# A change to a kernel

A Trainium2 kernel in raw Bass. Each change is traced through the code before it is run; then its result is given, and at the end why.

## The inputs

From the reference program:

~~~python
D_MODEL = 1024
BATCH = 1
SEQ = 256
DEPTH = 1
N_MEM = 256
GRID_W = 64
EPS = 1e-6
ATT_HEADS = 8
ATT_KV_HEADS = 2
ATT_HEAD_DIM = 64
ATT_Q_DIM = ATT_HEADS * ATT_HEAD_DIM
ATT_KV_DIM = ATT_KV_HEADS * ATT_HEAD_DIM
ATT_BLOCK = 128
ROPE_THETA = 10000.0
ROPE_PAIRS_PER_AXIS = ATT_HEAD_DIM // 4
HG_HEADS = 4
HG_HEAD_K = 128
HG_HEAD_V = 128
HG_KEY_DIM = HG_HEADS * HG_HEAD_K
HG_VAL_DIM = HG_HEADS * HG_HEAD_V
HG_CHUNK = 32
MIX_WIDTH = ATT_Q_DIM + HG_VAL_DIM
IN_SPLITS = (ATT_Q_DIM, ATT_KV_DIM, ATT_KV_DIM, HG_KEY_DIM, HG_KEY_DIM, HG_KEY_DIM, HG_VAL_DIM, HG_VAL_DIM)
N_IN = ATT_Q_DIM + 2 * ATT_KV_DIM + 3 * HG_KEY_DIM + 2 * HG_VAL_DIM
X_HEADS = 4
X_HEAD_DIM = D_MODEL // X_HEADS
D_FF = 2816
CONV_W = 3
CHUNK = 64
Q_BLOCK = 128
RMS_EPS = 1e-6
MAX_STREAM_OFFSET_CHUNKS = 512
DA_HEADS = 8
DA_HEAD_DIM = 64
DA_QK_WIDTH = DA_HEADS * 2 * DA_HEAD_DIM
DA_V_DIM = 2 * DA_HEAD_DIM
DA_V_WIDTH = DA_HEADS * DA_V_DIM
MLA_HEADS = 8
MLA_Q_RANK = 384
MLA_KV_RANK = 256
def setup_inputs(seed=0):
    out = dict(first_inputs(seed))
    for name, value in second_inputs(seed + 1).items():
        if name != "x":
            out[name + "_2"] = value
    return out
def setup_inputs(seed=0):
    import zlib
    import numpy as np
    out = dict(_drawn_inputs(seed))
    spreads = {}
    factors = {'q_norm_g': 8.0,
     'k_norm_g': 6.89,
     'conv_b': 3.45,
     'lambda_q1_2': 64.0,
     'lambda_k1_2': 5.265,
     'lambda_q2_2': 36.04,
     'lambda_k2_2': 27.048,
     'da_subln_2': 13.831,
     'q_a_norm_2': 8.0,
     'kv_a_norm_2': 4.694,
     'ln_ffn_post_2': 2.782}
    for name, (base, spread) in spreads.items():
        noise = np.random.default_rng([zlib.crc32(name.encode()), seed]).standard_normal(out[name].shape)
        drawn = base * np.exp(spread * noise) if base else spread * noise
        out[name] = jnp.asarray(drawn.astype(out[name].dtype))
    for name, factor in factors.items():
        out[name] = (out[name] * factor).astype(out[name].dtype)
    return out
~~~

## The kernel

This version passes the check below. Parts that the changes do not touch are left out, as marked.

~~~python
from contextlib import ExitStack
import numpy as np
import concourse.bass as bass
from concourse import mybir
F32 = mybir.dt.float32
F32R = mybir.dt.float32r
BF16 = mybir.dt.bfloat16
I32 = mybir.dt.int32
ALU = mybir.AluOpType
ACT = mybir.ActivationFunctionType
AX = mybir.AxisListType
P = 128
S = 256
D = 1024
KT = D // P
R = S // P
# ... lines 17 to 26 left out
DA_HEADS, DA_DIM = 8, 64
MLA_HEADS, MLA_NOPE, MLA_ROPE = 8, 128, 64
MLA_QK = MLA_NOPE + MLA_ROPE
# ... lines 30 to 38 left out
C_IDENT = 0
# ... lines 40 to 78 left out
class Banks:
# ... lines 80 to 83 left out
        self.at = {}
    def take(self, pe, key, bank, readers=1):
        if self.releases[bank]:
            pe.wait_ge(self.emptied[bank], self.releases[bank])
        self.uses[bank] += 1
        self.releases[bank] += readers
        self.at[key] = (bank, self.uses[bank], self.releases[bank])
    def full(self, key):
        bank, use, _ = self.at[key]
        return self.filled[bank], use
    def empty_but_last(self, key):
        bank, _, done = self.at[key]
        return self.emptied[bank], done - 1
    def empty(self, key):
        bank, _, done = self.at[key]
        return self.emptied[bank], done
    def fill(self, key):
        return self.filled[self.at[key][0]]
    def release(self, key):
        return self.emptied[self.at[key][0]]
def build(nc, a, out):
    ctx = ExitStack()
    with ctx:
# ... lines 107 to 115 left out
        B, B_AT = [], []
# ... lines 117 to 131 left out
        probs = sb("probs", [P, 4, R * S])
        probsT = sb("probsT", [P, 2, 2 * S])
# ... lines 134 to 136 left out
        ident = cst[:, C_IDENT:C_IDENT + P]
# ... lines 138 to 146 left out
        def pair(T, at=0, k=KT, n=S):
# ... lines 148 to 169 left out
        qa, oa = v3(B[1], 0, R, D), v3(B[1], 0, R, D)
# ... lines 171 to 174 left out
        siga, sigb = v3(B[5], 0, R, D), v3(B[6], 0, R, D)
        merged, y_a = siga, v3(B[1], 0, R, D)
        qaT, vb = v3(B[7], 0, KT, S), v3(B[7], 0, R, D)
        kaT, qrT = v3(B[8], 0, KT, S), v3(B[8], 0, 4, S)
        lat_sq = B[9]
        qr, krT = v3(B[9], 0, R, 512), v3(B[9], 6 * S, 2, S)
# ... lines 181 to 197 left out
        bank = [ctx.enter_context(nc.psum_tensor(f"ps{i}", [P, 512], F32)) for i in range(8)]
        G, M = [0, 1, 2, 3], [4, 5, 6, 7]
        banks = Banks([sem(f"filled{i}") for i in range(8)], [sem(f"emptied{i}") for i in range(8)])
# ... lines 201 to 209 left out
        smax = {n: stat(R * u) for n, u in units_of.items()}
        ssum = {n: stat(R * u) for n, u in units_of.items()}
        lb_e, lb, lb_left, lb_max = stat(16), stat(8), stat(8), stat(8)
        lam_dot, lam_e, lam, lam_inv = stat(2), stat(2), stat(1), stat(R * DA_HEADS)
# ... lines 214 to 228 left out
        ROPE2 = {n: 2 * (1 + max(i for i, o in enumerate(ROPE2_ORDER) if o[0] == n)) for n in ("kr", "qa", "ka", "qr")}
# ... lines 230 to 241 left out
        at = COL_CONVB - P
# ... lines 243 to 252 left out
        def s(name):
            if name not in named:
                named[name] = sem(name)
            return named[name]
# ... lines 257 to 337 left out
        pieces, pieces_of = [], {}
# ... lines 339 to 412 left out
        def _(pe):
# ... lines 414 to 447 left out
            def gemm_rows(name, T, part=None, readers=1):
# ... lines 449 to 451 left out
                keys = [f"{name}.{r}" for r in range(R)]
# ... lines 453 to 522 left out
            def turn(key, src, tiles, b, readers):
                banks.take(pe, key, b, readers)
                for j, k in enumerate(tiles):
                    for r in range(R):
                        mm = pe.transpose(bank[b][:, j * S + r * P:j * S + (r + 1) * P],
                                          src[:, r, k * P:(k + 1) * P], ident)
                mm.then_inc(banks.fill(key), 1)
# ... lines 530 to 616 left out
            def attend(name, units, ready, scores, values, spans, fill=(), v_every=1, at_once=1):
                turned = [u for u in range(units) if (u + 1) % v_every == 0]
                for step in range(units + 2):
                    if step < units and step % at_once == 0:
                        if step == 0:
                            ready()
                        keys = [f"{name}.s{u}" for u in range(step, step + at_once)]
                        for u, key in enumerate(keys, step):
                            banks.take(pe, key, M[u % 2], R)
                        done = scores(step, [bank[banks.at[key][0]] for key in keys])
                        for key, mm in zip(keys, done):
                            mm.then_inc(banks.fill(key), 1)
                    if step >= 1 and step - 1 in turned:
                        u = step - 1
                        pe.wait_ge(s(f"{name}_probs"), turned.index(u) + 1)
                        key = f"{name}.t{u}"
                        banks.take(pe, key, M[2])
                        for kt in range(2):
                            for r in range(R):
                                if kt * P < spans[r]:
                                    mm = pe.transpose(
                                        bank[M[2]][:, kt * S + r * P:kt * S + (r + 1) * P],
                                        probs[:, u % 4, r * S + kt * P:r * S + (kt + 1) * P], ident)
                        mm.then_inc(banks.fill(key), 1)
                    if step >= 2 and step - 2 in turned:
                        u = step - 2
                        n = turned.index(u)
                        pe.wait_ge(*banks.empty(f"{name}.t{u}"))
                        key = f"{name}.o{u}"
                        banks.take(pe, key, M[3])
                        mm = values(u, bank[M[3]], probsT[:, n % 2, :])
                        mm.then_inc(banks.fill(key), 1)
                    if step < len(fill):
                        f, args = fill[step]
                        f(*args)
                    reached[f"{name}.{step}"] = piece_at[0]
# ... lines 653 to 673 left out
            attend("att1", ATT_HEADS, ready1, by_rows(scores1, (S, S)), values1, (S, S),
                   fill=[(cols_half, ("xkv1", memT, 0)), (cols_half, ("xkv1", memT, 1)),
# ... lines 676 to 707 left out
            def ffn(f, T, before, before_T, before_held, norm):
# ... lines 709 to 715 left out
                for it in range(2):
                    for r in range(R):
                        pe.wait_ge(*banks.empty(f"f{f}.in{it}.{r}"))
                    for j in range(2):
# ... lines 720 to 727 left out
                        mm.then_inc(banks.fill(key), 1)
                def up(i):
                    for j in range(2):
# ... lines 731 to 733 left out
                        for c in range(2):
# ... lines 735 to 738 left out
                            if c == 1:
                                mm.then_inc(banks.fill(key), 1)
# ... lines 741 to 768 left out
                def last_down(r, turned=lambda: None):
# ... lines 770 to 772 left out
                    for c in range(2):
# ... lines 774 to 778 left out
                        mm.then_inc(banks.fill(key), 1)
# ... lines 780 to 818 left out
            def turn_rope(name, src, done):
                pe.wait_ge(s("rope2"), done)
                for m in range(4):
                    turn(f"{name}T.{m}", src, [2 * m, 2 * m + 1], M[m], 1)
            gemm_rows("va0", hT2)
            turn_rope("qa", qa, ROPE2["qa"])
            gemm_rows("va1", hT2)
            turn_rope("ka", ka, ROPE2["ka"])
            def masked(o, lo, hi):
                blocks = o.rearrange("p (a n) -> p a n", n=P // 2)[:, 1:8:6, :]
                return pe.matmul(blocks, mask_rows[lo:hi, 0:P],
                                 mask_rows[lo:hi, P:2 * P].rearrange("p (a n) -> p a n", a=2),
                                 start=False, stop=True, skip_group_check=True)
            def ready_da():
                pe.wait_ge(s("mask_ready"), 1)
                for n in ("qaT", "kaT"):
                    for m in range(4):
                        pe.wait_ge(*banks.empty(f"{n}.{m}"))
# ... lines 837 to 857 stand in the diff
                if key == "uq0.0":
                    uq_ready()
                m, w = next_piece(name)
                banks.take(pe, key, next_g())
                for j in range(2):
                    o = bank[banks.at[key][0]][:, j * S:(j + 1) * S]
                    for i in range(Q_RANK // P):
                        mm = products(o, [t[:, i, j] for t in w], [t[:, i, :] for t in cqT],
                                      i == 0, i == Q_RANK // P - 1)
                mm.then_inc(banks.fill(key), 1)
# ... lines 868 to 872 left out
            def uq_rope(c, r):
# ... lines 874 to 883 left out
                mm.then_inc(banks.fill(key), 1)
                if r == 1:
                    piece_used(m, mm, key)
            def ukv_k(i):
                m, w = next_piece("ukv")
                for b in range(2):
# ... lines 890 to 896 left out
                    mm.then_inc(banks.fill(key), 1)
                piece_used(m, mm, key)
            def ukv_v(c):
                m, w = next_piece("ukv")
                for r in range(R):
                    key = f"ukv.v{c}{r}"
                    banks.take(pe, key, next_g())
# ... lines 904 to 906 left out
                    mm.then_inc(banks.fill(key), 1)
                piece_used(m, mm, key)
            gates_by_piece = [(n, (q, q + 1)) for n in ("ga0", "ga1", "gb0", "gb1") for q in range(4)]
            def gate_pieces(count):
                for _ in range(count):
                    n, part = gates_by_piece.pop(0)
                    gemm_rows(n, hT2, part)
            def run(*work):
                for f, *args in work:
                    f(*args)
            def turn_oa(part):
                pe.wait_ge(s("oa_rows"), R * (part + 1))
                for m in (2 * part, 2 * part + 1):
# ... lines 920 to 939 stand in the diff
                    pe.wait_ge(*banks.empty(k))
            def scores_mla(h, os):
                o = os[0]
                for r, n in enumerate((P, S)):
                    q = slice(r * P, (r + 1) * P)
                    pe.matmul(o[:, r * S:r * S + n], qnT[:, h, q], knT[:, h, 0:n], start=(r == 0), stop=False,
                              skip_group_check=True)
                    pe.matmul(o[:, r * S:r * S + n], qrT[:, h // 2, q], krT[:, h % 2, 0:n], start=False, stop=False,
                              skip_group_check=True)
                return [masked(o, 0, P)]
            def values_mla(h, o, pT):
                if h % 4 == 0:
                    for r in range(R):
                        pe.wait_ge(*banks.empty(f"ukv.v{h // 4}{r}"))
                return values_T(vb, [(h * P, P)], h, o, pT, (P, S))
            by_piece = [(gemm_rows, (f"w_proj_a_2{c}", oaT, (q, q + 1))) for c in range(2) for q in range(4)]
            attend("mla", MLA_HEADS, ready_mla, scores_mla, values_mla, (P, S),
                   fill=[(ukv_v, (1,)), (run, ((turn_oa, 1), (gemm_rows, *by_piece[0][1])))] + by_piece[1:])
# ... lines 958 to 968 left out
        def _(sp):
            def load(name):
                for before in raw_before[name]:
                    sp.wait_ge(*lo_done(pieces_of[before][-1]))
# ... lines 973 to 1008 left out
        def _(pool):
            done = [0]
            def step(ins):
                done[0] += 1
                ins.then_inc(s("pool_step"), 1)
                pool.wait_ge(s("pool_step"), done[0])
# ... lines 1015 to 1050 left out
            pool.tensor_tensor(kdiag, KD[:, 0:NS], KD[:, NS:2 * NS], ALU.add).then_inc(s("scan_pool"), 1)
# ... lines 1052 to 1054 left out
            for n in range(LEVELS - 1):
                h = 1 << n
                for b in range(2):
                    pool.wait_ge(*banks.full(f"level{n + 1}.{b}"))
# ... lines 1059 to 1083 left out
            for n, name in enumerate(ROPE2_ORDER):
# ... lines 1085 to 1095 left out
                pool.tensor_tensor(o[:, :, 0], o[:, :, 0], t[:, :, 1], ALU.add).then_inc(s("rope2"), 1)
                pool.tensor_tensor(o[:, :, 1], o[:, :, 1], t[:, :, 0], ALU.add).then_inc(s("rope2"), 1)
                if name[0] == "kr":
                    r = name[2]
                    pool.wait_ge(s("rope2"), 2 * (n + 1))
                    pool.tensor_copy(kr[:, r, 64:128], kr[:, r, 0:64]).then_inc(s("kr_rows"), 1)
            rstd_oa(1)
            for r in range(R):
                for c in range(2):
                    pool.wait_ge(*banks.empty(f"w_proj_a_2{c}.{r}"))
                    pool.wait_ge(s("gates"), 2 * r + 1)
                    q = slice(c * 512, (c + 1) * 512)
                    pool.tensor_tensor(merged[:, r, q], y_a[:, r, q], siga[:, r, q], ALU.mult
                                       ).then_inc(s("y_a_gated"), 1)
            for r in range(R):
                rstd_rows("w_o_2", r)
                rstd_rows("ln_ffn_pre_2", r)
            for r in range(R):
                rstd_rows("ffn2", r)
        @block.scalar
        def _(act):
            act.dma_start(cst[:, :], a["tables"]).then_inc(s("const_in"), 16)
# ... lines 1118 to 1124 stand in the diff
                          ("w_proj_b_21", 6): banks.full(f"mla.o{MLA_HEADS - 1}"),
                          ("w_o_20", 7): (s("y_a_gated"), 4)}
            def ahead(upto):
                while hi_at[0] < min(upto, len(pieces)):
                    m = hi_at[0]
                    hi_at[0] += 1
                    name, src, _ = pieces[m]
                    if m < 2:
                        act.wait_ge(s("first_half_in"), 16)
                    else:
                        act.wait_ge(raw_sem[name], raw_count[name])
                    if piece_before[m] is not None:
                        act.wait_ge(*used_at[piece_before[m]])
                    if (name, home[m]) in lent_after:
                        act.wait_ge(*lent_after[name, home[m]])
                    act.activation(piece_pair(m)[0], src, ACT.Copy).then_inc(s("hi_done"), 1)
            def ahead_of(name, n):
                ahead(pieces_of[name][0] + n)
            def pre_norm(name, src, waits, T, gain, between, added=None, before=None, after=lambda: None):
# ... lines 1144 to 1147 left out
                for r in range(R):
                    if not added:
                        act.activation(rows[:, r, :], src[:, r, :], ACT.Square,
                                       accum_out=stats[name][0][:, r:r + 1]).then_inc(s(f"{name}_sq"), 1)
                    else:
                        for c in range(2):
                            act.wait_ge(s(added), 2 * r + c + 1)
                            q = slice(c * 512, (c + 1) * 512)
                            act.activation(rows[:, r, q], src[:, r, q], ACT.Square,
                                           accum_out=stats[name][0][:, 2 * c + r:2 * c + r + 1]
# ... lines 1158 to 1168 left out
                for m in range(4):
                    key = f"{name}.{m}"
                    act.wait_ge(*banks.full(key))
# ... lines 1172 to 1175 left out
                    i.then_inc(banks.release(key), 1)
                if name == "pre_mix_g":
                    between()
            def hi_of(key, T, m, scale=1.0):
                act.wait_ge(*banks.full(key))
                act.activation(T[0][:, 2 * m:2 * m + 2, :], bank[banks.at[key][0]][:, :].rearrange(
                    "p (j n) -> p j n", n=S), ACT.Copy, scale=scale).then_inc(banks.release(key), 1)
# ... lines 1183 to 1190 left out
            act.activation(lam_e, lam_dot, ACT.Exp).then_inc(s("lam_exp"), 1)
            ahead_of("hff", 7)
            act.wait_ge(s("lb_shift"), 2)
            act.activation(lb_e, lb_e, ACT.Exp).then_inc(s("lb_exp"), 1)
            def apply(key, dst, func):
                act.wait_ge(*banks.full(key))
                act.activation(dst, bank[banks.at[key][0]][:, 0:512], func).then_inc(banks.release(key), 1)
# ... lines 1198 to 1203 left out
            def scan_inputs():
                for d, n in enumerate(("ff", "fb")):
                    act.wait_ge(s(f"{n}_ready"), 2)
                    for half in range(2):
                        lo = d * NS + half * 512
                        act.activation(KD[:, lo:lo + 512], FD[:, lo:lo + 512], ACT.Identity,
                                       bias=1.0, scale=-1.0).then_inc(s("k_ready"), 1)
# ... lines 1211 to 1216 left out
            def take_rows(key, dst, n=512, scale=None):
                act.wait_ge(*banks.full(key))
                act.activation(dst, bank[banks.at[key][0]][:, 0:n], ACT.Copy,
                               scale=1.0 if scale is None else scale).then_inc(banks.release(key), 1)
            def gather_keys(n):
# ... lines 1222 to 1225 left out
                for b in range(2):
                    act.wait_ge(*banks.full(f"level{n - 1}.{b}"))
                for d in range(2):
                    dst = kdiag.rearrange("p (b two h) -> p b two h", two=2, h=h)[:, :, d, :]
                    act.activation(dst, side(KD, d, h, d), ACT.Copy).then_inc(s("scan_keys"), 1)
# ... lines 1231 to 1242 left out
            for r in range(R):
                take_rows(f"akv.{r}", qkv[:, r, 512:768], 256)
# ... lines 1245 to 1250 left out
            ahead(reached["level7"] - 1)
            apply("hg.0", hgate[:, 0, :], ACT.Silu)
            ahead(reached["level7"])
            apply("hg.1", hgate[:, 1, :], ACT.Silu)
            take_rows("xkv0.0", xkT_flat[:, 0:512])
            ahead(reached["level7"] + 2)
            take_rows("xkv0.1", xkT_flat[:, 512:1024])
            take_rows("q1T.0", B[2][:, 0:512], scale=ATT_DIM ** -0.5)
            take_rows("q1T.1", B[2][:, 512:1024], scale=ATT_DIM ** -0.5)
            for r in range(R):
                act.wait_ge(*banks.full(f"rec.{r}"))
# ... lines 1262 to 1268 stand in the diff
                                   accum_out=stats["oa"][0][:, at:at + 1]).then_inc(s("oa_sq"), 1)
            def attend(name, units, spans, fill=(), v_every=1, limit=len(pieces)):
                turned = [u for u in range(units) if (u + 1) % v_every == 0]
                for step in range(units + 1):
                    if step < units:
                        u = step
                        act.wait_ge(s(f"{name}_max"), (1 if spans[0] == S else R) * (u + 1))
                        if u >= 4:
                            before = u - 4 if u - 4 in turned else u - 3
                            act.wait_ge(*banks.full(f"{name}.t{before}"))
                        key = f"{name}.s{u}"
                        b = M[u % 2]
                        for r in range(R):
                            act.activation(probs[:, u % 4, r * S:r * S + spans[r]],
                                           bank[b][:, r * S:r * S + spans[r]], ACT.Exp,
                                           bias=smax[name][:, R * u + r:R * u + r + 1],
                                           accum_out=ssum[name][:, R * u + r:R * u + r + 1]
                                           ).then_inc(banks.release(key), 1)
                    if step < units:
                        ahead(min(reached[f"{name}.{step}"] + 1, limit))
                    if step >= 1 and step - 1 in turned:
                        u = step - 1
                        n = turned.index(u)
                        key = f"{name}.t{u}"
                        act.wait_ge(*banks.full(key))
                        if n >= 2:
                            act.wait_ge(*banks.full(f"{name}.o{turned[n - 2]}"))
                        if spans[0] == S:
                            act.activation(probsT[:, n % 2, :], bank[M[2]][:, :], ACT.Copy
                                           ).then_inc(banks.release(key), 1)
                        else:
                            act.activation(probsT[:, n % 2, 0:S], bank[M[2]][:, 0:S], ACT.Copy)
                            act.activation(probsT[:, n % 2, S + P:2 * S], bank[M[2]][:, S + P:2 * S], ACT.Copy
                                           ).then_inc(banks.release(key), 1)
                    if step < len(fill):
                        f, args = fill[step]
# ... lines 1305 to 1312 stand in the diff
                         (lambda: None, ()),
                         (take_rows, ("xkv2.0", xv[:, 0, 0:512])), (take_rows, ("xkv2.1", xv[:, 1, 0:512]))])
            def post(name, keys, first=0):
                for i, key in enumerate(keys, first):
                    act.wait_ge(*banks.full(key))
                    act.activation(rows[:, i % 2, (i // 2) * 512:(i // 2 + 1) * 512],
                                   bank[banks.at[key][0]][:, :], ACT.Square,
                                   accum_out=stats[name][0][:, i:i + 1]).then_inc(s(f"{name}_sq"), 1)
            def post_rows(name, between=lambda: None):
                keys = [f"{name}{c}.{r}" for c in range(2) for r in range(R)]
                post(name, keys[:2])
                ahead_of(f"{name}1", 4)
                between()
                post(name, keys[2:], 2)
            squared = [0]
            def square_rows(name, c, r, src):
                squared[0] += 1
                act.activation(squares(squared[0]), src, ACT.Square, accum_out=stats[name][0][:, 2 * c + r:2 * c + r + 1]
                               ).then_inc(s(f"{name}_sq"), 1)
            def post_rows_of(name, key, c, r):
                act.wait_ge(*banks.full(key))
# ... lines 1334 to 1338 left out
            def tiles_hi(name, T, gain, r, half):
                key = f"{name}.{r}{half}"
                act.wait_ge(*banks.full(key))
# ... lines 1342 to 1345 left out
                i.then_inc(banks.release(key), 1)
# ... lines 1347 to 1405 left out
            def conv_middle(i, g, j):
                key = f"f1.{'gv'[j]}{i}"
                act.wait_ge(*banks.full(key))
# ... lines 1409 to 1438 left out
            for name, n in (("cq", Q_RANK), ("ckv", KV_RANK)):
                ahead_of("ckvr" if name == "cq" else "ka0", 3)
                for r in range(R):
                    key = f"{name}.{r}" if name == "cq" else f"ckvr.{r}"
                    act.wait_ge(*banks.full(key))
                    at = (0 if name == "cq" else R * Q_RANK) + r * n
                    act.activation(lat_sq[:, at:at + n], bank[banks.at[key][0]][:, 0:n],
                                   ACT.Square, accum_out=stats[name][0][:, r:r + 1]).then_inc(s(f"{name}_sq"), 1)
            ahead_of("ka1", 3)
            act.wait_ge(*banks.full("krT"))
            act.wait_ge(s("krT_zero"), 1)
            for i in range(2):
                d = slice(i * MLA_ROPE, (i + 1) * MLA_ROPE)
                k = act.activation(krT[d, i, :], bank[banks.at["krT"][0]][d, 0:S], ACT.Copy)
            k.then_inc(banks.release("krT"), 1)
            ahead_of("va0", 3)
            ahead_of("va1", 3)
            for r in range(R):
                take_rows(f"va0.{r}", va[:, r, 0:512])
            for m in range(4):
                take_rows(f"qaT.{m}", B[7][:, m * 512:(m + 1) * 512], 512, DA_DIM ** -0.5)
            ahead_of("ga0", 3)
            for r in range(R):
# ... lines 1462 to 1470 stand in the diff
                    take_rows(f"uq{c}.{i}", B[2][:, lo:lo + 512], 512, MLA_QK ** -0.5)
# ... lines 1472 to 1493 stand in the diff
                    act.wait_ge(*banks.empty(f"ga{c}.{r}"))
                    act.wait_ge(*banks.empty(f"gb{c}.{r}"))
            ahead_of("w_proj_b_20", 4)
            for r in range(R):
                for i, gate in enumerate((siga, sigb)):
                    act.activation(gate[:, r, :], gate[:, r, :], ACT.Sigmoid).then_inc(s("gates"), 1)
                    if i == 0:
                        ahead_of("w_proj_b_21", 2 * r + 2)
            ahead_of("w_o_20", 2)
            def merged_hi(r, half):
                key = f"mergedT.{r}{half}"
                act.wait_ge(*banks.full(key))
                act.activation(mergedT[0][:, 4 * half:4 * half + 4, r * P:(r + 1) * P],
                               bank[banks.at[key][0]][:, :].rearrange("p (j n) -> p j n", n=P), ACT.Copy
                               ).then_inc(banks.release(key), 1)
# ... lines 1509 to 1514 left out
            def gate_silu(i, g):
                key = f"f2.g{i}"
                act.wait_ge(*banks.full(key))
                if i >= 2:
                    act.wait_ge(*banks.empty(f"f2.v{i - 2}"))
                act.activation(ffe[g], bank[banks.at[key][0]][:, :], ACT.Silu).then_inc(banks.release(key), 1)
# ... lines 1521 to 1525 left out
        def _(dve):
            done = [0]
            def mark(ins):
                done[0] += 1
                ins.then_inc(s("dve_step"), 1)
            def own():
                dve.wait_ge(s("dve_step"), done[0])
            def step(ins):
                mark(ins)
                own()
            def psum(key, n=512):
                dve.wait_ge(*banks.full(key))
                return bank[banks.at[key][0]][:, 0:n]
            dve.tensor_copy(COL[:, :], psum("cols", COL_END)).then_inc(banks.release("cols"), 1)
            lo_at = [0]
            def ahead(upto):
                while lo_at[0] < min(upto, len(pieces)):
                    m = lo_at[0]
                    lo_at[0] += 1
                    if lo_there[m][0] != "lo_dve":
                        continue
                    dve.wait_ge(s("hi_done"), m + 1)
                    high, low = piece_pair(m)
                    dve.tensor_tensor(low, pieces[m][1], high.bitcast(F32), ALU.subtract).then_inc(s("lo_dve"), 1)
            def ahead_of(name, n):
                ahead(pieces_of[name][0] + n)
            def pre_norm(name, src, T, gain, before, between, after=lambda: None):
# ... lines 1553 to 1561 left out
                for m in range(4):
# ... lines 1563 to 1570 left out
                    i.then_inc(banks.release(key), 1)
                if name == "pre_mix_g":
                    between()
            def lo_of(key, T, m, gain=None):
# ... lines 1575 to 1581 left out
                i.then_inc(banks.release(key), 1)
# ... lines 1583 to 1608 left out
            full = ang[:, 3].rearrange("p r d -> p (r d)")
# ... lines 1610 to 1621 left out
            dve.tensor_reduce(lam_dot, lamv[:, 0:4:2, :], AX.X, ALU.add).then_inc(s("lam_dots"), 1)
# ... lines 1623 to 1647 left out
            def keep_level(n):
                for b in range(2):
                    key = f"level{n}.{b}"
                    src = psum(key).rearrange("p (b n) -> p b n", n=P)
                    if n == 0 or n == LEVELS:
                        dst = (Adiag if n == 0 else Aoff)[:, 4 * b:4 * b + 4, :]
                        dve.tensor_copy(dst, src).then_inc(banks.release(key), 1)
# ... lines 1655 to 1745 left out
            def attend(name, units, spans, take, fill=(), v_every=1):
                turned = [u for u in range(units) if (u + 1) % v_every == 0]
                for n in range(units + 2):
                    if 1 <= n <= units:
# ... lines 1750 to 1758 left out
                        elif u % 2 == 1:
                            first = [probs[:, (u - 1) % 4, r * S:r * S + spans[r]] for r in range(R)]
                            d0 = ssum[name][:, R * (u - 1):R * u]
# ... lines 1762 to 1768 left out
                    if n < units:
                        z = psum(f"{name}.s{n}")
                        if spans[0] == S:
                            dve.tensor_reduce(smax[name][:, R * n:R * n + R],
                                              z.rearrange("p (r k) -> p r k", r=R), AX.X, ALU.max,
                                              negate=True).then_inc(s(f"{name}_max"), 1)
                        else:
                            for r in range(R):
                                dve.tensor_reduce(smax[name][:, R * n + r:R * n + r + 1],
                                                  z[:, r * S:r * S + spans[r]], AX.X, ALU.max,
                                                  negate=True).then_inc(s(f"{name}_max"), 1)
                    if n < units:
                        ahead(reached[f"{name}.{n}"] + 1)
                    if n < len(fill):
                        f, args = fill[n]
# ... lines 1784 to 1839 left out
            def tiles_lo(name, T, gain, r, half):
                key = f"{name}.{r}{half}"
                dve.wait_ge(*banks.empty_but_last(key))
                for j in range(4):
# ... lines 1844 to 1848 left out
                    i.then_inc(s(f"{name}_T") if j < 3 else banks.release(key), 1)
# ... lines 1850 to 1873 left out
            def ffn_out(f, i, g, val, waits, prod_sem, made):
# ... lines 1875 to 1877 left out
                if i >= FF_TS:
                    dve.wait_ge(*used_at[pieces_of[f"f{f}.d{i - FF_TS}"][-1]])
# ... lines 1880 to 1905 left out
            def conv_taps(i, g, j):
                key = f"f1.{'gv'[j]}{i}"
                o = bank[banks.at[key][0]]
                for last in range(2):
                    for c in range(2):
# ... lines 1911 to 1919 left out
                        dve.scalar_tensor_tensor(dst, src, COL[:, at:at + 1], dst, ALU.mult, ALU.add
                                                 ).then_inc(banks.release(key) if last and c else s("ffn1_tap"), 1)
# ... lines 1922 to 1950 left out
            def rotate(z):
# ... lines 1952 to 1955 left out
                if n >= 4:
                    dve.wait_ge(s("rope2"), 2 * (n - 3))
# ... lines 1958 to 1963 left out
                if item[0] != "kr":
                    i.then_inc(banks.release(rope2_key(item)), 1)
# ... lines 1966 to 1973 left out
            for name, dst, n in (("cq", cq, Q_RANK), ("ckv", ckv, KV_RANK)):
                if name == "ckv":
                    ahead_of("ka0", 3)
                for r in range(R):
# ... lines 1978 to 1983 left out
                    dve.tensor_scalar(dst[:, r, :], z[:, 0:n], stats[name][1][:, r:r + 1], None,
                                      ALU.mult).then_inc(banks.release(key), 1)
# ... lines 1986 to 1988 left out
            def take_gained(key, T, tiles, gain):
                o = psum(key, S * len(tiles))
                for j, k in enumerate(tiles):
                    mark(dve.tensor_scalar(T[0][:, k, :], o[:, j * S:(j + 1) * S], COL[:, gain + k:gain + k + 1],
                                           None, ALU.mult))
                own()
                for j, k in enumerate(tiles):
# ... lines 1996 to 1998 left out
                i.then_inc(banks.release(key), 1)
            take_gained("cqT.0", cqT, [0, 1], COL_QA)
            take_gained("cqT.1", cqT, [2], COL_QA)
            take_gained("ckvT", ckvT, [0, 1], COL_KVA)
            ahead_of("va0", 3)
            for r in range(R):
                rotate_bank(f"ka1.{r}", 8)
            ahead_of("va1", 3)
            ahead_of("ga0", 3)
# ... lines 2008 to 2024 stand in the diff
                step(dve.tensor_scalar(f, f, 1.0 - LAMBDA_INIT, None, ALU.mult))
                for r in range(R):
# ... lines 2027 to 2034 stand in the diff
                    dve.tensor_copy(vb[:, r, c * 512:(c + 1) * 512], psum(key)).then_inc(banks.release(key), 1)
            take_v(0)
            def take_a(c, r):
                key = f"w_proj_a_2{c}.{r}"
                dve.tensor_copy(y_a[:, r, c * 512:(c + 1) * 512], psum(key)).then_inc(banks.release(key), 1)
            def oaT_lo(part):
                for m in (2 * part, 2 * part + 1):
# ... lines 2042 to 2045 left out
            attend("mla", MLA_HEADS, (P, S), take_mla,
                   fill=[(normalise_oa, (1,)), (take_v, (1,)), (oaT_lo, (1,)), (lambda: None, ()), (lambda: None, ()),
                         (take_a, (0, 0)), (take_a, (0, 1)), (lambda: None, ()), (lambda: None, ()),
                         (lambda: (take_a(1, 0), take_a(1, 1)), ())])
            ahead_of("w_proj_b_20", 4)
            ahead_of("w_proj_b_21", 4)
            def merge_rows(c, r):
# ... lines 2053 to 2055 left out
                dve.tensor_tensor(sigb[:, r, q], psum(key), sigb[:, r, q], ALU.mult).then_inc(banks.release(key), 1)
# ... lines 2057 to 2059 left out
                dve.tensor_tensor(m, m, sigb[:, r, q], ALU.add).then_inc(s("merged"), 1)
            def merged_lo(r, half):
# ... lines 2062 to 2064 left out
                dve.tensor_tensor(low, bank[banks.at[key][0]][:, :].rearrange("p (j n) -> p j n", n=P),
                                  high.bitcast(F32), ALU.subtract).then_inc(banks.release(key), 1)
# ... lines 2067 to 2110 left out
~~~

## The check

Each version is built for the chip and then run in the instruction-level simulator with its race detector on. The run must end, and the outputs must be finite and agree with the reference within bounds. A version can fail by a data race, a semaphore race, a deadlock, NaN or inf, wrong values, a read of memory that it has not written, or a refusal by the build. The simulator fills memory that was never written with NaN and refuses most reads of bytes that still belong to an earlier tile. The race detector takes semaphore waits and drains, with what follows from them, as order. Queue order serves between TensorE's matmuls and transposes, except in the row-tile case below; on another engine it does not order a compute instruction's write after an earlier compute instruction's read, whatever the distance. It also counts as data races, when nothing orders them, two engines on one PSUM bank and 32-partition quadrant, reads included; two matmuls from different row tiles of one tiling mode into one bank and quadrant; and two Pool instructions in which different Q7 cores both read or both write the same 16 partitions, the cores being counted from each operand's start partition. A wait on an engine's compute instruction covers its earlier compute instructions. Most reads of SBUF or PSUM bytes last written under another tensor's name are refused, padding included.

## Change 1, to the kernel above

~~~diff
--- before.py
+++ after.py
@@ -837,21 +837,36 @@
                 for n in ("va0", "va1"):
                     for r in range(R):
                         pe.wait_ge(*banks.empty(f"{n}.{r}"))
-            def scores_da(u, os):
-                h = u // 2
-                halves_of = [(o, slice(i * DA_DIM, (i + 1) * DA_DIM)) for i, o in enumerate(os)]
+            def scores_da(h):
+                keys = [f"da.s{2 * h + i}" for i in range(2)]
+                for i, key in enumerate(keys):
+                    banks.take(pe, key, M[i], R)
                 for r, n in enumerate((P, S)):
-                    for o, d in halves_of:
-                        pe.matmul(o[:, r * S:r * S + n], qaT[d, h, r * P:(r + 1) * P], kaT[d, h, 0:n],
+                    for i in range(2):
+                        d = slice(i * DA_DIM, (i + 1) * DA_DIM)
+                        pe.matmul(bank[M[i]][:, r * S:r * S + n], qaT[d, h, r * P:(r + 1) * P], kaT[d, h, 0:n],
                                   start=(r == 0), stop=False, skip_group_check=True)
-                return [masked(o, d.start, d.stop) for o, d in halves_of]
-            def values_da(u, o, pT):
-                h = u // 2
+                for i, key in enumerate(keys):
+                    masked(bank[M[i]], i * DA_DIM, (i + 1) * DA_DIM).then_inc(banks.fill(key), 1)
+            def turn_probs_da(h):
+                pe.wait_ge(s("da_probs"), h + 1)
+                key = f"da.t{h}"
+                banks.take(pe, key, M[2])
                 for r in range(R):
                     for kt in range(r + 1):
-                        mm = pe.matmul(o[:, r * P:(r + 1) * P], pT[:, kt * S + r * P:kt * S + (r + 1) * P],
+                        mm = pe.transpose(bank[M[2]][:, kt * S + r * P:kt * S + (r + 1) * P],
+                                          probs[:, (2 * h + 1) % 4, r * S + kt * P:r * S + (kt + 1) * P], ident)
+                mm.then_inc(banks.fill(key), 1)
+            def values_da(h):
+                pe.wait_ge(*banks.empty(f"da.t{h}"))
+                key = f"da.o{h}"
+                banks.take(pe, key, M[3])
+                pT = probsT[:, h % 2, :]
+                for r in range(R):
+                    for kt in range(r + 1):
+                        mm = pe.matmul(bank[M[3]][:, r * P:(r + 1) * P], pT[:, kt * S + r * P:kt * S + (r + 1) * P],
                                        va[:, kt, h * P:(h + 1) * P], start=(kt == 0), stop=(kt == r))
-                return mm
+                mm.then_inc(banks.fill(key), 1)
             def uq_nope(c, half):
                 name = f"uq{c}"
                 key = f"{name}.{half}"
@@ -920,20 +935,27 @@
                     b = next_g()
                     turn(f"oaT.{m}", oa, [2 * m, 2 * m + 1], b, 2)
                     operand(2 * m, f"oaT.{m}")
-            fill_da = [(gate_pieces, (1 + step % 2,)) for step in range(10)] + [
-                (gate_pieces, (1,)),
-                (run, ((uq_nope, 0, 0), (uq_nope, 0, 1))),
-                (run, ((uq_rope, 0, 0), (uq_rope, 0, 1))),
-                (run, ((uq_nope, 1, 0), (uq_nope, 1, 1))),
-                (run, ((uq_rope, 1, 0), (uq_rope, 1, 1))),
-                (run, ((ukv_k, 0), (ukv_k, 1))),
-                (run, ((ukv_v, 0),)),
-                (run, ((turn_oa, 0),))]
-            attend("da", 2 * DA_HEADS, ready_da, scores_da, values_da, (P, S), fill=fill_da, v_every=2,
-                   at_once=2)
-            pe.wait_ge(s("rope2"), ROPE2["qr"])
-            for m in range(2):
-                turn(f"qrT.{m}", qr, [2 * m, 2 * m + 1], M[m], 1)
+            def turn_qr():
+                pe.wait_ge(s("rope2"), ROPE2["qr"])
+                for m in range(2):
+                    turn(f"qrT.{m}", qr, [2 * m, 2 * m + 1], M[m], 1)
+            gate_pieces(1)
+            ready_da()
+            behind_probs = {h: ((gate_pieces, 1),) for h in range(1, 6)} | {
+                0: (), 6: ((uq_rope, 0, 0), (uq_rope, 0, 1)), 7: ((uq_rope, 1, 0), (uq_rope, 1, 1)),
+                8: ((turn_qr,), (ukv_v, 0))}
+            behind_values = {h: ((gate_pieces, 2),) for h in range(5)} | {
+                5: ((uq_nope, 0, 0), (uq_nope, 0, 1)), 6: ((uq_nope, 1, 0), (uq_nope, 1, 1)),
+                7: ((ukv_k, 0), (ukv_k, 1)), 8: ((turn_oa, 0),)}
+            for h in range(DA_HEADS + 1):
+                if h < DA_HEADS:
+                    scores_da(h)
+                if h > 0:
+                    turn_probs_da(h - 1)
+                run(*behind_probs[h])
+                if h > 0:
+                    values_da(h - 1)
+                run(*behind_values[h])
             def ready_mla():
                 for k in [f"qrT.{m}" for m in range(2)] + ["krT"] + [f"ukv.{i}" for i in range(4)] + \
                         [f"uq{c}.{i}" for c in range(2) for i in range(2)]:
@@ -1118,7 +1140,7 @@
             for t, lo, src in COL_PARTS[1::2]:
                 act.dma_start(stage_col[t][lo:lo + src.shape[0], :], src).then_inc(s("col_in"), 16)
             hi_at = [0]
-            lent_after = {("w_proj_b_20", 3): banks.full(f"da.o{2 * DA_HEADS - 1}"),
+            lent_after = {("w_proj_b_20", 3): banks.full(f"da.o{DA_HEADS - 1}"),
                           ("w_proj_b_21", 4): banks.full(f"mla.s{MLA_HEADS - 1}"),
                           ("w_proj_b_21", 5): banks.full(f"mla.s{MLA_HEADS - 1}"),
                           ("w_proj_b_21", 8): banks.full(f"mla.s{MLA_HEADS - 1}"),
@@ -1262,7 +1284,7 @@
                 act.activation(recsq[:, r, :], bank[banks.at[f"rec.{r}"][0]][:, :], ACT.Square).then_inc(s("rec_squares"), 1)
             ahead(reached["level8"] + 2)
             def square_oa(h):
-                act.wait_ge(*banks.empty(f"da.o{2 * h + 1}"))
+                act.wait_ge(*banks.empty(f"da.o{h}"))
                 for r in range(R):
                     at = h // 4 * 8 + r * 4 + h % 4
                     act.activation(oa_square[:, r * P:(r + 1) * P], oa[:, r, h * P:(h + 1) * P], ACT.Square,
@@ -1305,8 +1327,6 @@
                         f(*args)
                     if f"{name}.{step}" in reached:
                         ahead(min(reached[f"{name}.{step}"] + 2, limit))
-                    if name == "da" and step >= 3 and step % 2 == 1:
-                        square_oa(step // 2 - 1)
             attend("att1", ATT_HEADS, (S, S),
                    fill=[(lambda: None, ()),
                          (take_rows, ("xkv1.0", xkT_flat[:, 1024:1536])), (take_rows, ("xkv1.1", xkT_flat[:, 1536:2048])),
@@ -1462,9 +1482,9 @@
                 take_rows(f"va1.{r}", va[:, r, 512:1024])
             for m in range(0, 4, 2):
                 take_rows(f"kaT.{m}", B[8][:, m * 512:(m + 1) * 512], 512)
-            fill_da = [(lambda: None, ())] * 17
-            def take_gate(n, c, r):
-                take_rows(f"{n}{c}.{r}", {"ga": siga, "gb": sigb}[n][:, r, c * 512:(c + 1) * 512])
+            def take_gate(n, c):
+                for r in range(R):
+                    take_rows(f"{n}{c}.{r}", {"ga": siga, "gb": sigb}[n][:, r, c * 512:(c + 1) * 512])
             def take_nope(c):
                 for i in range(2):
                     lo = (2 * c + i) * 512
@@ -1472,22 +1492,54 @@
             def take_keys(c):
                 for i in (2 * c, 2 * c + 1):
                     take_rows(f"ukv.{i}", B[4][:, i * 512:(i + 1) * 512], 512)
-            for at, *args in ((3, "ga", 0, 0), (4, "ga", 0, 1), (6, "ga", 1, 0), (7, "ga", 1, 1),
-                              (8, "gb", 0, 0), (9, "gb", 0, 1), (11, "gb", 1, 0)):
-                fill_da[at] = (take_gate, args)
-            fill_da[12] = (lambda: (take_gate("gb", 1, 1), take_nope(0)), ())
-            fill_da[14] = (take_nope, (1,))
-            fill_da[15] = (lambda: (take_keys(0), ahead_of("ukv", 3)), ())
-            attend("da", 2 * DA_HEADS, (P, S), fill=fill_da, v_every=2)
+            def take_qr():
+                for m in range(2):
+                    take_rows(f"qrT.{m}", B[8][:, m * 512:(m + 1) * 512], 512, MLA_QK ** -0.5)
+            def turned_da(h):
+                key = f"da.t{h}"
+                act.wait_ge(*banks.full(key))
+                if h >= 2:
+                    act.wait_ge(*banks.full(f"da.o{h - 2}"))
+                act.activation(probsT[:, h % 2, 0:S], bank[M[2]][:, 0:S], ACT.Copy)
+                act.activation(probsT[:, h % 2, S + P:2 * S], bank[M[2]][:, S + P:2 * S], ACT.Copy
+                               ).then_inc(banks.release(key), 1)
+            def exp_da(h):
+                if h >= 2:
+                    act.wait_ge(*banks.full(f"da.t{h - 2}"))
+                for u in (2 * h, 2 * h + 1):
+                    act.wait_ge(s("da_max"), R * (u + 1))
+                    for r, n in enumerate((P, S)):
+                        act.activation(probs[:, u % 4, r * S:r * S + n], bank[M[u % 2]][:, r * S:r * S + n], ACT.Exp,
+                                       bias=smax["da"][:, R * u + r:R * u + r + 1],
+                                       accum_out=ssum["da"][:, R * u + r:R * u + r + 1]
+                                       ).then_inc(banks.release(f"da.s{u}"), 1)
+            first_gate = pieces_of["ga0"][0]
+            takes_first = {2: ("ga", 0), 3: ("ga", 1), 4: ("gb", 0), 6: ("gb", 1)}
+            for h in range(DA_HEADS + 1):
+                if h in takes_first:
+                    take_gate(*takes_first[h])
+                if h == 7:
+                    take_nope(1)
+                ahead(first_gate + 3 * h + 3)
+                if h > 0:
+                    turned_da(h - 1)
+                if h < DA_HEADS:
+                    exp_da(h)
+                    if h == 6:
+                        take_nope(0)
+                    ahead(first_gate + 3 * h + 4)
+                    if h == 7:
+                        take_keys(0)
+                    if h > 0:
+                        square_oa(h - 1)
+                    ahead(first_gate + 3 * h + 5)
+            take_qr()
+            take_keys(1)
             square_oa(DA_HEADS - 1)
-            take_keys(1)
-            ahead_of("ukv", 4)
             def oaT_half(part):
                 for m in (2 * part, 2 * part + 1):
                     hi_of(f"oaT.{m}", oaT, m, COL[:, COL_SUBG:COL_SUBG + 1])
             oaT_half(0)
-            for m in range(2):
-                take_rows(f"qrT.{m}", B[8][:, m * 512:(m + 1) * 512], 512, MLA_QK ** -0.5)
             attend("mla", MLA_HEADS, (P, S), fill=[(lambda: None, ())] * 2 + [(oaT_half, (1,))])
             for c in range(2):
                 for r in range(R):
@@ -2008,17 +2060,34 @@
             for m in (1, 3):
                 dve.tensor_copy(B[8][:, m * 512:(m + 1) * 512], psum(f"kaT.{m}")
                                 ).then_inc(banks.release(f"kaT.{m}"), 1)
-            fill_da = [(lambda: None, ())] * 17
             def rotate_queries(c):
                 for r in range(R):
                     rotate_bank(f"uq{c}.rope{r}", 4)
-            fill_da[13] = (rotate_queries, (0,))
-            fill_da[14] = (lambda: normalise_oa(0), ())
-            fill_da[15] = (rotate_queries, (1,))
-            def take_da(u, o):
-                h = u // 2
-                return dve.tensor_copy(oa[:, :, h * P:(h + 1) * P],
-                                       o[:, 0:R * P].rearrange("p (r n) -> p r n", r=R))
+            def take_da(h):
+                key = f"da.o{h}"
+                dve.tensor_copy(oa[:, :, h * P:(h + 1) * P], psum(key, R * P).rearrange("p (r n) -> p r n", r=R)
+                                ).then_inc(banks.release(key), 1)
+            def max_da(h):
+                for u in (2 * h, 2 * h + 1):
+                    z = psum(f"da.s{u}")
+                    for r, n in enumerate((P, S)):
+                        dve.tensor_reduce(smax["da"][:, R * u + r:R * u + r + 1], z[:, r * S:r * S + n], AX.X, ALU.max,
+                                          negate=True).then_inc(s("da_max"), 1)
+            def probs_da(h):
+                u = 2 * h
+                for i in range(2):
+                    dve.wait_ge(*banks.empty(f"da.s{u + i}"))
+                d = ssum["da"][:, R * u:R * u + 2 * R]
+                step(dve.reciprocal(d, d))
+                d0, d1 = d[:, 0:R], d[:, R:2 * R]
+                mark(dve.tensor_scalar(d1, d1, lam, None, ALU.mult))
+                p0, p1 = ([probs[:, (u + i) % 4, r * S:r * S + n] for r, n in enumerate((P, S))] for i in range(2))
+                for r in range(R):
+                    mark(dve.tensor_scalar(p0[r], p0[r], d0[:, r:r + 1], None, ALU.mult))
+                own()
+                for r in range(R):
+                    i = dve.scalar_tensor_tensor(p1[r], p1[r], d1[:, r:r + 1], p0[r], ALU.mult, ALU.add)
+                i.then_inc(s("da_probs"), 1)
             def normalise_oa(part):
                 dve.wait_ge(s("oa_rstd"), part + 1)
                 f = stats["oa"][1][:, 8 * part:8 * part + 8]
@@ -2027,8 +2096,20 @@
                     g = oa[:, r, part * 4 * P:(part + 1) * 4 * P].rearrange("p (h d) -> p h d", d=P)
                     dve.tensor_tensor(g, g, f[:, r * 4:(r + 1) * 4].unsqueeze(2).to_broadcast([P, 4, P]),
                                       ALU.mult).then_inc(s("oa_rows"), 1)
-            attend("da", 2 * DA_HEADS, (P, S), take_da, fill=fill_da, v_every=2)
-            ahead_of("ukv", 3)
+            first_gate = pieces_of["ga0"][0]
+            for h in range(DA_HEADS + 1):
+                if h < DA_HEADS:
+                    max_da(h)
+                    ahead(first_gate + 3 * h + 3)
+                    probs_da(h)
+                if h == 6:
+                    rotate_queries(0)
+                    normalise_oa(0)
+                if h == 7:
+                    rotate_queries(1)
+                if h > 0:
+                    take_da(h - 1)
+                ahead(first_gate + min(3 * h + 5, 3 * DA_HEADS + 3))
             def take_v(c):
                 for r in range(R):
                     key = f"ukv.v{c}{r}"
~~~

### Trace

1. Hunks in order.
 - PE helpers: `scores_da(h)`, `turn_probs_da(h)` and `values_da(h)` replace the generic attend. Banks M[0..3] = 4..7; keys `da.s0..15`, `da.t0..7`, `da.o0..7`.
 - PE schedule: one gate piece, then nine trips with `behind_probs`/`behind_values`; `turn_qr` moves into trip 8.
 - `lent_after` and `square_oa`: keys renumbered to `da.o{h}`; the hook in ACT attend is removed.
 - ACT: `take_gate` takes both rows; `turned_da`, `exp_da`, `take_qr`, new `ahead(first_gate + ...)` counts.
 - DVE: `max_da`, `probs_da`, `take_da(h)`, a new loop, and `ahead` counts.

2. Piece order on PE. Gates: 1 before the loop, 2 behind values for h=0..4 (10), 1 behind probs for h=1..5 (5): 16, the length of `gates_by_piece`. Then uq_nope 0 (trip 5), uq_rope 0 (trip 6), uq_nope 1 (6), uq_rope 1 (7), ukv_k 0,1 (7), ukv_v 0 (8). That is the old order, so `next_piece` hands out the same pieces. Counted from first_gate, PE has used 3h+3 pieces at the end of trip h: 3, 6, ..., 18 (trip 5), 21, 24, and 25 at trip 8 (one piece for both `uq_rope` rows).

3. Are pieces ready when PE needs them? In trip h PE uses index 3h behind probs, and 3h+1, 3h+2 behind values. At the end of trip h-1 ACT and DVE both reach `ahead(... 3h+2)`, indices up to 3h+1. Index 3h+2 comes from `ahead(3h+3)`, which ACT issues before `turned_da(h-1)` and DVE issues after `max_da(h)`; `max_da` needs only `scores_da(h)`, which PE issues first. At h=8 PE uses index 24; trip 7 ended with count 26. Before that, trip 0 uses indices 0..2, covered by `ahead_of("ga0", 3)`.

4. Can ACT block on a piece slot? `act.wait_ge(*used_at[piece_before[m]])`. At the start of trip h ACT makes index 3h+2 while PE, without `turned_da(h-1)`, can reach index 3h. A reuse distance of two or more pieces suffices. The slot table is left out. At mid-trip the new index is 3h+3, with PE free to use 3h+2 (banks in step 5), and at the end 3h+4. The old code's `ahead(reached+2)` went equally far: 27 at its last step, as here (`3*8+3`). No cycle in the printed lines.

5. G banks, rotating by four through `next_g`, if `gemm_rows` takes two per gate. gb0 starts in trip 2 behind values and needs ga0's banks: ACT takes ga0 at the head of trip 2; ga0's fourth piece is PE trip 1 behind probs. gb1 starts in trip 4 behind probs; ga1 is taken at ACT trip 3, after its last piece in PE trip 2. uq0.0/uq0.1 (trip 5) need gb0, taken at ACT trip 4. uq_rope 0 (trip 6) needs gb1, taken at the head of ACT trip 6; gb1's last piece is PE trip 5 behind probs. uq_nope 1 needs `take_nope(0)`, placed after `exp_da(6)` and before the next `ahead`. uq_rope 1 (trip 7) needs `rotate_queries(0)`, DVE trip 6. ukv.0,1 need `take_nope(1)` (head of ACT trip 7); ukv.2,3 need `rotate_queries(1)` (DVE trip 7). ukv.v00,v01 need `take_keys(0)` (ACT trip 7, after `ahead(25)`). oaT.0,1 need `take_keys(1)` after the ACT loop. Each release precedes anything that waits on the later fill.

6. Core cycle, middle trip h=3. PE: s6,s7 after exp_da(2) has released s4,s5. DVE: four reduces, da_max from 12 to 16. ACT: `turned_da(2)` waits t2 full, which needs da_probs 3 from DVE trip 2; then exp_da(3) waits da_max 14 and 16. DVE `probs_da(3)` waits both units emptied, da_probs becomes 4. DVE `take_da(2)` waits o2, whose values need turned_da(2). ACT `square_oa(2)` waits that release, after exp_da(3) is already issued. First trip: exp_da(0) has no waits but da_max 2 and 4. Last: trip 8 runs turned_da(7), values_da(7), take_da(7) with no scores. It closes.

7. Does DVE in trip 6 stall? `rotate_queries(0)` needs PE trip 6 behind probs, after `turn_probs_da(5)` (da_probs 6, DVE trip 5). `normalise_oa(0)` needs oa_rstd 1, from squares of heads 0..3, finished in ACT trip 4. Pool's placement of `rstd_oa(0)` is left out, but rotate 0, normalise 0, rotate 1 is the old DVE order too.

8. PSUM collisions. ACT reads M[u%2] only after `R * (u + 1)`, both DVE reduces of that unit; DVE is then on the other bank. PE reuses the bank after two releases, matching `banks.take(pe, key, M[i], R)` and the two `exp_da` increments. t has one reader count and one increment, on the second copy; o likewise. Row tile 0 writes only bank 4 and row tile 64 only bank 5, so the Trainium skill's warning on two row tiles in one bank is not met. `turn_qr` takes M[0], M[1] after s14, s15 are emptied.

9. SBUF reuse. exp_da(h) rewrites probs slots of h-2 after t(h-2) full: PE read the odd slot, and PE's da_probs wait puts DVE's read of the even slot earlier. `probsT[h%2]` is rewritten after o(h-2) full. Fresh-run mla exps write probs after turned_da(7) saw t7 full; mla's probsT writes wait for mla.t0, queued on PE behind values_da(7), and mla.t0's completion covers that read.

10. Aliases. qrT is B[8], kaT's storage: `take_qr` waits qrT full, behind scores_da(7) on PE. vb is B[7], qaT's storage: `take_v(0)` waits ukv.v00, also behind scores_da(7). oa is B[1], as qa was: take_da(0) follows the qaT turns through PE.

11. DVE arithmetic. `d = ssum["da"][:, R*u : R*u+2R]` is four columns; `step` waits for the reciprocal; `own()` precedes the reads of d1 and p0. Result p1·(lam/sum1) + p0/sum0. Is lam negative as `ALU.add` needs? Its definition is left out; with `ready` kept and only the scheduling moved, no printed line contradicts it. Transposes read slot `(2 * h + 1) % 4`, where p1 was written, over the spans 128 and 256 that were written; copies take columns 0:256 and 384:512, exactly the transposed ones. All operands are SBUF or one PSUM input, from partition 0, so legal on DVE.

12. Correction to step 11: the phrase on scheduling proves nothing about the sign; it stays an unseen line. Renumbered uses: `lent_after` uses da.o7, `square_oa` da.o{h}; other printed lines name no old da key, and `reached["da..."]` has no printed reader after the hunks.

13. Forecast: no fault is established. The riskiest access is exp_da's overwrite of probs slots, closed by `act.wait_ge(*banks.full(f"da.t{h - 2}"))`; the riskiest wait is PE's trip 6 uq_nope 1, closed by `take_nope(0)` before `ahead`. What remains is the slot distance and the sign of lam, both unseen. The version is expected to pass.

Verdict before the run: it passes the check (chance of passing: 83 in 100).

### Result

The version passed the check. It also gave the right result on a Trainium2 chip.

## Why change 1 passed

A near version deadlocked:

~~~text
DeadlockException: Deadlock detected!
simulate(): machine quiescent with 56 timeline(s) still parked — deadlock:
  core 0 I-4288: parked on SemWait { wait: SyncWait { sync_type: semaphore, id: 108, ant_name: Some("emptied0"), wait_mode: sem_ge_imm, wait_value: Some(25), wait_reg: None }, receive_overhead_ns: 29 }
  core 0 I-6338: parked on SemWait { wait: SyncWait { sync_type: semaphore, id: 123, ant_name: Some("lo_dve"), wait_mode: sem_ge_imm, wait_value: Some(189), wait_reg: None }, receive_overh
~~~

From that version to this one:

~~~diff
--- before.py
+++ after.py
@@ -2110,5 +2110,5 @@
                 if h > 0:
                     take_da(h - 1)
-                ahead(first_gate + 3 * h + 5)
+                ahead(first_gate + min(3 * h + 5, 3 * DA_HEADS + 3))
             def take_v(c):
                 for r in range(R):
~~~

The riskiest place is the end of DVE's new loop, where the split of weight pieces can outrun ACT. DVE's `ahead` does `dve.wait_ge(s("hi_done"), m + 1)`, so each low part needs ACT's high part.

ACT's last `ahead` before `mla` is trip 8's `ahead(first_gate + 3 * h + 3)`, a count of 27. Its next one stands in the `mla` attend, behind `act.wait_ge(s(f"{name}_max"), ...)`, which DVE meets only after its loop and `take_v(0)`. DVE's cap `3 * DA_HEADS + 3` is also 27, so it asks for nothing ACT has not already made. At h=7 both forms give 26; only trip 8 differs.

The near version asked for 29. DVE would wait on `hi_done` for offset 27 or 28 (which of them is a `lo_dve` piece is not printed), while ACT waits for `mla_max`.

The message agrees. `lo_dve` at 189 is likely SP's wait in `load`, `sp.wait_ge(*lo_done(pieces_of[before][-1]))`, for a low part that never came. `emptied0` at 25 is likely PE taking a G bank whose release stands behind DVE's stalled queue. The message names neither engine. The rule comes from the code: each engine runs its stream in order, so a wait must not precede the work its producer awaits.

The trace in hindsight. The forecast was right, but the deciding line was not tested. Step 3 compared piece counts for PE's needs and step 6 closed the score loop with "It closes"; neither set DVE's trip 8 `min(...)` of 27 against ACT's 27, and step 13 named other risks.

No step states a falsehood. The recounts hold: 16 gate pieces, 25 used by trip 8, `da_max` 12 to 16, copies over 0:256 and 384:512.

Step 4's slot distance, step 7's `rstd_oa(0)` and steps 11 and 12's sign of `lam` rested on left-out lines. The pass settles them for these inputs; the chip run also gave the right result.

To carry over. When a loop with look-ahead over shared pieces is rewritten on two engines, compare their last-trip counts: the consumer must not ask for more than the producer makes before its next wait on work that stands behind that ask in the consumer's stream.
